# A change to a kernel

A Trainium2 kernel in Tile. Each change is traced through the code before it is run; then its result is given, and at the end why.

## The inputs

From the reference program:

~~~python
D_MODEL = 2048
BATCH = 1
SEQ = 256
DEPTH = 2
N_MIXERS = 2
N_FOX = (DEPTH + 1) // 2
N_SWA = DEPTH // 2
Q_BLOCK = 128
FOX_HEADS = 16
FOX_HEAD_DIM = D_MODEL // FOX_HEADS
FOX_WIDTH = FOX_HEADS * FOX_HEAD_DIM
SWA_HEAD_DIM = 64
SWA_Q_HEADS = D_MODEL // SWA_HEAD_DIM
SWA_KV_HEADS = SWA_Q_HEADS // 8
SWA_GROUP = SWA_Q_HEADS // SWA_KV_HEADS
SWA_WINDOW = 128
ROPE_THETA = 500000.0
ROPE_DIM = SWA_HEAD_DIM // 4
D_FF = 5632
CONV_WIDTH = 3
DEEPNORM_ALPHA = (2.0 * DEPTH) ** 0.25
DEEPNORM_BETA = (8.0 * DEPTH) ** -0.25
LN_EPS = 1e-5
ADA_SCALE = 0.2
MAX_POS_OFFSET = 4096
kernel_name = "hybrid_fox_swa_sink_convffn_deepnorm_adaln"
_drawn_inputs = setup_inputs
def setup_inputs(seed: int = 0) -> dict:
    key = jax.random.key(seed)
    ks = jax.random.split(key, 20)
    f32 = jnp.float32
    n = lambda k, shape, s: (jax.random.normal(k, shape, f32) * s)
    D = D_MODEL
    x = n(ks[0], (BATCH, SEQ, D), 1.0)
    c = n(ks[1], (BATCH, D), 1.0)
    offset = jax.random.randint(ks[2], (BATCH, 1), 0, MAX_POS_OFFSET, dtype=jnp.int32)
    positions = (offset + jnp.arange(SEQ, dtype=jnp.int32)[None, :]).astype(jnp.int32)
    fox_w_in = n(ks[3], (N_FOX, D, 3 * FOX_WIDTH + FOX_HEADS), D ** -0.5)
    fox_b_f = n(ks[4], (N_FOX, FOX_HEADS), 0.1)
    fox_w_o = n(ks[5], (N_FOX, FOX_WIDTH, D), FOX_WIDTH ** -0.5 * DEEPNORM_BETA)
    swa_w_in = n(ks[6], (N_SWA, D, (SWA_Q_HEADS + 2 * SWA_KV_HEADS) * SWA_HEAD_DIM), D ** -0.5)
    swa_sinks = n(ks[7], (N_SWA, SWA_Q_HEADS), 0.5)
    swa_w_o = n(ks[8], (N_SWA, SWA_Q_HEADS * SWA_HEAD_DIM, D), (SWA_Q_HEADS * SWA_HEAD_DIM) ** -0.5 * DEEPNORM_BETA)
    ada_w = n(ks[9], (DEPTH, D, 6 * D), ADA_SCALE * D ** -0.5)
    ada_b = n(ks[10], (DEPTH, 6 * D), 0.02)
    ffn_w_up = n(ks[11], (DEPTH, D, 2 * D_FF), D ** -0.5)
    ffn_conv_w = n(ks[12], (DEPTH, CONV_WIDTH, 2 * D_FF), CONV_WIDTH ** -0.5)
    ffn_conv_b = n(ks[13], (DEPTH, 2 * D_FF), 0.02)
    ffn_w_down = n(ks[14], (DEPTH, D_FF, D), D_FF ** -0.5 * DEEPNORM_BETA)
    ln_mix_g = 1.0 + n(ks[15], (DEPTH, D), 0.02)
    ln_mix_b = n(ks[16], (DEPTH, D), 0.02)
    ln_ffn_g = 1.0 + n(ks[17], (DEPTH, D), 0.02)
    ln_ffn_b = n(ks[18], (DEPTH, D), 0.02)
    return {"x": x, "c": c, "positions": positions,
            "fox_w_in": fox_w_in, "fox_b_f": fox_b_f, "fox_w_o": fox_w_o,
            "swa_w_in": swa_w_in, "swa_sinks": swa_sinks, "swa_w_o": swa_w_o,
            "ada_w": ada_w, "ada_b": ada_b,
            "ffn_w_up": ffn_w_up, "ffn_conv_w": ffn_conv_w, "ffn_conv_b": ffn_conv_b, "ffn_w_down": ffn_w_down,
            "ln_mix_g": ln_mix_g, "ln_mix_b": ln_mix_b, "ln_ffn_g": ln_ffn_g, "ln_ffn_b": ln_ffn_b}
def setup_inputs(seed=0):
    import zlib
    import numpy as np
    out = dict(_drawn_inputs(seed))
    spreads = {}
    factors = {'fox_b_f': 6.275, 'swa_sinks': 8.0, 'ada_b': 2.834, 'ffn_conv_b': 6.378}
    for name, (base, spread) in spreads.items():
        noise = np.random.default_rng([zlib.crc32(name.encode()), seed]).standard_normal(out[name].shape)
        drawn = base * np.exp(spread * noise) if base else spread * noise
        out[name] = __import__('jax').numpy.asarray(drawn.astype(out[name].dtype))
    for name, factor in factors.items():
        out[name] = (out[name] * factor).astype(out[name].dtype)
    return out
~~~

## The kernel

This version passes the check below. Parts that the changes do not touch are left out, as marked.

~~~python
import math
from contextlib import ExitStack
import numpy as np
import concourse.bass as bass
import concourse.tile as tile
from concourse import mybir
from concourse._compat import with_exitstack
F32 = mybir.dt.float32
F32R = mybir.dt.float32r
I32 = mybir.dt.int32
AF = mybir.ActivationFunctionType
ALU = mybir.AluOpType
AX = mybir.AxisListType
P = 128
D = 2048
S = 256
NT = S // P
KC = D // P
DEPTH = 2
FH = 16
FW = 2048
SQ = 32
SKV = 4
SG = SQ // SKV
DH2 = 64
DFF = 5632
CW = 3
ALPHA = (2.0 * DEPTH) ** 0.25
EPS = 1e-5
ROPE_DIM = 16
ROPE_THETA = 500000.0
NEG = -1.0e30
WB = 512
UK = 4
@with_exitstack
def hybrid_trunk(ctx: ExitStack, tc: tile.TileContext, a: dict, out: bass.AP):
    nc = tc.nc
    if []:
        ctx.enter_context(tc.manual_schedule(engines={getattr(mybir.EngineType, e) for e in []}))
    f32 = lambda t: t.bitcast(F32)
    cst = ctx.enter_context(tc.tile_pool(name="cst", bufs=1))
    wp = ctx.enter_context(tc.tile_pool(name="wp", bufs=10))
    hl = ctx.enter_context(tc.tile_pool(name="hl", bufs=4))
    gp = ctx.enter_context(tc.tile_pool(name="gp", bufs=24))
    tp = ctx.enter_context(tc.tile_pool(name="tp", bufs=4))
    sp = ctx.enter_context(tc.tile_pool(name="sp", bufs=4))
    psp = ctx.enter_context(tc.tile_pool(name="psp", bufs=8, space=bass.MemoryType.PSUM))
    def wtile(name="w"):
        return wp.tile([P, 2, WB], F32, tag="w", name=name)
    def gtile(name="g"):
        return gp.tile([P, 2, S], F32R, tag="g", name=name)
    def ttile(name="t"):
        return tp.tile([P, 2 * S], F32, tag="t", name=name)
    def bank(name="sm"):
        return psp.tile([P, 512], F32, tag="ps", name=name)
    def w_banks():
        return [bank("ws").rearrange("p (a s) -> p a s", a=2) for _ in range(2)]
    def x_banks():
        return [bank("xs") for _ in range(NT)]
    def mm(o, lhsT, rhs, start=False, stop=False, **kw):
        return nc.tensor.matmul(o, lhsT, rhs, start=start, stop=stop, **kw)
    def pin(ins, on=True):
        if on:
            tc.keep_in_program_order(ins)
    def split(h, l, src):
        nc.scalar.copy(h, src)
        nc.vector.tensor_tensor(l, src, f32(h), op=ALU.subtract)
    def split_v(h, l, src):
        nc.vector.tensor_copy(h, src)
        nc.vector.tensor_tensor(l, src, f32(h), op=ALU.subtract)
    rows0 = ttile("rows0").rearrange("p (a b) -> p a b", b=P)
    NADA = 6 * KC
# ... lines 73 to 75 left out
    ident = cst.tile([P, P], F32, name="ident")
# ... lines 77 to 79 left out
    ones = cst.tile([P, P], F32, name="ones")
    nc.gpsimd.memset(ones, 1.0)
    mask = cst.tile([P, 3, P], F32, name="mask")
# ... lines 83 to 87 left out
    sel = cst.tile([P, 2, FH], F32, name="sel")
# ... lines 89 to 93 left out
    x = cst.tile([P, NT, D], F32, name="x")
    csil = cst.tile([KC, P], F32, name="csil")
    nc.scalar.activation(csil, rows0[:KC, 0, :], AF.Silu)
    cact = cst.tile([P, KC], F32, name="cact")
# ... lines 98 to 100 left out
    acol = cst.tile([P, DEPTH, NADA], F32, name="acol")
# ... lines 102 to 104 left out
    NF = 2 * DFF // P
    HR = ROPE_DIM // 2
    lcol = cst.tile([P, 4, DEPTH, KC], F32, name="lcol")
    ccol = cst.tile([P, DEPTH, CW + 1, NF], F32, name="ccol")
    sink = cst.tile([P, SQ], F32, name="sink")
    nsink = cst.tile([P, SQ], F32, name="nsink")
    sint = cst.tile([P, NT, HR], F32, name="sint")
    cost = cst.tile([P, NT, HR], F32, name="cost")
    def columns():
        r = ttile("rows").rearrange("p (a b) -> p a b", b=P)
        for l in range(1, DEPTH):
            nc.gpsimd.dma_start(r[:NADA, l, :], adab[l])
        for q, nm in enumerate(("ln_mix_g", "ln_mix_b", "ln_ffn_g", "ln_ffn_b")):
            nc.gpsimd.dma_start(r[q * 32:(q + 1) * 32, 0, :], a[nm].rearrange("l (r p) -> (l r) p", p=P))
        yield
        for l in range(1, DEPTH):
            pt = bank()
            nc.tensor.transpose(pt[:, :NADA], r[:NADA, l, :], ident[:NADA, :NADA])
            yield
            nc.vector.tensor_copy(acol[:, l, :], pt[:, :NADA])
        pt = bank()
        nc.tensor.transpose(pt[:, :P], r[:, 0, :], ident)
        yield
        nc.vector.tensor_copy(lcol.rearrange("p a b c -> p (a b c)"), pt[:, :P])
        for l in range(DEPTH):
            r = ttile("rows").rearrange("p (a b) -> p a b", b=P)
            for j in range(CW):
                nc.gpsimd.dma_start(r[:NF, j, :], a["ffn_conv_w"][l, j].rearrange("(r p) -> r p", p=P))
            nc.gpsimd.dma_start(r[:NF, CW, :], a["ffn_conv_b"][l].rearrange("(r p) -> r p", p=P))
            yield
            pt = bank()
            for j in range(CW + 1):
                nc.tensor.transpose(pt[:, j * NF:(j + 1) * NF], r[:NF, j, :], ident[:NF, :NF])
            yield
            nc.vector.tensor_copy(ccol[:, l].rearrange("p a b -> p (a b)"), pt[:, :(CW + 1) * NF])
    def rotary():
        nc.gpsimd.dma_start(sink, a["swa_sinks"][0].partition_broadcast(P))
        posr = cst.tile([NT, P], I32, name="posr")
        nc.gpsimd.dma_start(posr, a["positions"].rearrange("b (t p) -> (b t) p", p=P))
        yield
        nc.vector.tensor_scalar_mul(nsink, sink, -1.0)
        posf = cst.tile([NT, P], F32, name="posf")
        nc.vector.tensor_copy(posf, posr)
        yield
        pt = bank()
        nc.tensor.transpose(pt[:, :NT], posf, ident[:NT, :NT])
        yield
        posc = cst.tile([P, NT], F32, name="posc")
        nc.vector.tensor_copy(posc, pt[:, :NT])
        inv = [float(np.float32(ROPE_THETA ** (-2.0 * i / ROPE_DIM))) for i in range(HR)]
        ang = cst.tile([P, NT, HR], F32, name="ang")
        for i in range(HR):
            nc.vector.tensor_scalar_mul(ang[:, :, i], posc, inv[i])
        nturn = cst.tile([P, NT, HR], F32, name="nturn")
        nint = cst.tile([P, NT, HR], I32, name="nint")
        nc.vector.tensor_scalar_mul(nturn, ang, 1.0 / (2.0 * math.pi))
        nc.vector.tensor_copy(nint, nturn)
        nc.vector.tensor_copy(nturn, nint)
        c1 = 6.28125
        c2 = float(np.float32(np.floor((2 * math.pi - c1) * 2 ** 21) / 2 ** 21))
        c3 = 2 * math.pi - c1 - c2
        for cc in (c1, c2, c3):
            nc.vector.scalar_tensor_tensor(ang, nturn, -cc, ang, op0=ALU.mult, op1=ALU.add)
        PI = float(np.nextafter(np.float32(math.pi), np.float32(0)))
        nc.vector.tensor_scalar(ang, ang, PI, -PI, op0=ALU.min, op1=ALU.max)
        nc.vector.scalar_tensor_tensor(nturn, ang, -1.0, ang, op0=ALU.mult, op1=ALU.max)
        nc.vector.tensor_scalar(nturn, nturn, -1.0, 0.5 * math.pi, op0=ALU.mult, op1=ALU.add)
        yield
        nc.scalar.activation(sint, ang, AF.Sin)
        nc.scalar.activation(cost, nturn, AF.Sin)
    feeds, post, work = [], [], []
    def then(fn):
        work.append(fn)
        if len(work) == 1 and not ahead[0]:
            settle()
    ahead = [0]
    def settle(left=0):
        while work and (ahead[0] > left or not left):
            f = work.pop(0)
            rest(f, *work)
            f()
    def rest(*items):
        n = 0
        for f in items:
            if f in residuals:
                residuals[f]()
                n += 1
            elif f in weights:
                n += 1
            if n > 2 - (items[0] not in weights):
                return
    residuals, weights = {}, set()
    def defer(gen):
        post.append(gen)
    def run_post():
        for g in list(post):
            if next(g, post) is post:
                post.remove(g)
    def flush():
        while post:
            run_post()
    def stream(wsrc, row0, col, ks, use):
        for kc in ks[::2]:
            r0 = (row0 + kc) * P
            w = wtile()
            pin(nc.sync.dma_start(w, wsrc[r0:r0 + 2 * P, col:col + WB].rearrange("(k p) f -> p k f", p=P)), False)
            h = hl.tile([P, 2, WB], F32R, tag="wh", name="wh")
            l = hl.tile([P, 2, WB], F32R, tag="wl", name="wl")
            pin(nc.scalar.copy(h, w), False)
            def go(kc=kc, h=h, l=l):
                ahead[0] -= 1
                run_post()
                use(kc, h, l)
                if feeds:
                    feeds.pop(0)()
                tick()
            def residual_(w=w, h=h, l=l, go=go):
                pin(nc.vector.tensor_tensor(l, w, f32(h), op=ALU.subtract), False)
                del residuals[go]
            ahead[0] += 1
            weights.add(go)
            residuals[go] = residual_
            work.append(go)
            settle(2)
    def x_mm(ps, kc, h, l, stat, last, first=0, ts=range(NT)):
        for t in ts:
            for i in range(2):
                xh, xl = stat(kc + i, t)
                mm(ps[t], xh, h[:, i, :], start=kc + i == first)
                mm(ps[t], xh, l[:, i, :])
                mm(ps[t], xl, h[:, i, :], stop=kc + i == last)
    def x_mm_end(ps, stat, nk, n):
        kept = []
        def use(kc, h, l):
            end = kc >= nk - 2 * n
            x_mm(ps, kc, h, l, stat, nk - 1, ts=(0,) if end else range(NT))
            if end:
                kept.append((kc, h, l))
            if kc + 2 >= nk:
                for e in kept:
                    x_mm(ps, *e, stat, nk - 1, ts=(1,))
        return use
    def w_mm(ps, kc, h, l, last=KC - 1, first=0):
        for i in range(2):
            for f in range(4):
                o = ps[f // 2][:, f % 2, :]
                wh, wl = h[:, i, f * P:(f + 1) * P], l[:, i, f * P:(f + 1) * P]
                mm(o, wh, hH[:, kc + i, :], start=kc + i == first and f % 2 == 0, skip_group_check=True)
                mm(o, wh, hL[:, kc + i, :], skip_group_check=True)
                mm(o, wl, hH[:, kc + i, :], stop=kc + i == last, skip_group_check=True)
    def x_stationary(wsrc, col, k0, nk, stat, end=0):
        ps = x_banks()
        use = x_mm_end(ps, stat, nk, end) if end else lambda kc, h, l: x_mm(ps, kc, h, l, stat, nk - 1)
        stream(wsrc, k0, col, list(range(nk)), use)
        return ps
    def w_stationary(wsrc, col):
        ps = w_banks()
        stream(wsrc, 0, col, list(range(KC)), lambda kc, h, l: w_mm(ps, kc, h, l))
        return ps
    bg = {"wait": [], "run": [], "n": 0, "at": 0, "gap": 1}
    def later(gens, lag=1):
        bg["wait"].extend((g, lag) for g in gens)
    def step():
        bg["n"] += 1
        for e in list(bg["run"]):
            e[1] += 1
            if e[1] % e[2] == 0 and next(e[0], bg) is bg:
                bg["run"].remove(e)
        if bg["wait"] and bg["n"] >= bg["at"]:
            g, lag = bg["wait"].pop(0)
            bg["at"] = bg["n"] + bg["gap"]
            if next(g, bg) is not bg:
                bg["run"].append([g, 0, lag])
    def drain():
        while bg["wait"] or bg["run"]:
            step()
    def tick():
        ada_tick()
        if not feeds:
            step()
# ... lines 285 to 288 left out
    held = []
    HELD = {(0,4):False,(1,4):False}
    def ada_vector(l, v):
        row = v % 3 == 2
        if (l, v) in HELD and HELD[l, v]:
            q = [cst.tile([P, 512], F32, tag=f"ha{i}", name="ha") for i in range(4)]
            part = lambda c, n: q[c // 512][:, c % 512:c % 512 + n]
            step_ = 512
        else:
            acc = cst.tile([P, D], F32, tag="acc", name="acc")
# ... lines 299 to 315 left out
        if row:
# ... lines 317 to 319 left out
            g = cst.tile([P, D], F32, tag="gate", name="gate")
# ... lines 321 to 327 left out
        ps = []
        def sums():
            ps.append(bank())
            for k in range(KC):
                pin(mm(ps[0][:, k:k + 1], part(k * P, P), ones[:, 0:1], start=True, stop=True))
        def finish():
            cv = cst.tile([P, KC], F32, tag=f"cv{v}", name="cv")
            pin(nc.vector.scalar_tensor_tensor(cv, ps[0][:, :KC], 1.0 if v % 3 else 0.0,
                                               acol[:, l, v * KC:(v + 1) * KC], op0=ALU.add, op1=ALU.add), True)
            cols[l, v] = cv
# ... lines 338 to 346 left out
    def release():
        for s_, _ in held:
            s_()
        for _, f_ in held:
            f_()
        held.clear()
        ada["held"] = False
    def ada_step():
        if ada["gen"] is None:
            if not ada_list or ada.get("held"):
                return
            ada["gen"] = ada_vector(*ada_list.pop(0))
        if next(ada["gen"], ada) is ada:
            ada["gen"] = None
    def ada_tick():
        ada["debt"] += ada["rate"]
        while ada["debt"] >= 1.0:
            ada["debt"] -= 1.0
            ada_step()
    def ada_need(l, v):
        while (l, v) not in cols and (l, v) not in gates and (l, v) not in ready_cols:
            ada_step()
    hH = cst.tile([P, KC, S], F32R, name="hH")
    hL = cst.tile([P, KC, S], F32R, name="hL")
    cst.tile([P, 24], F32, name="gap")
    def mod_turn(k, n=1):
        ps = [bank() for _ in range(n)]
        os = []
        for j in range(2):
            o = ps[j % n][:, j // n * S:(j // n + 1) * S]
            for t in range(NT):
                nc.tensor.transpose(o[:, t * P:(t + 1) * P], x[:, t, (k + j) * P:(k + j + 1) * P], ident)
            os.append(o)
        return os
    def mod_pair(G, B, k, ps, fast=False):
        tmp = ttile()
        if fast:
            for j in range(2):
                o = tmp[:, j * S:(j + 1) * S]
                g, b = G[:, k + j:k + j + 1], B[:, k + j:k + j + 1]
                nc.scalar.activation(hH[:, k + j, :], ps[j], AF.Identity, bias=b, scale=g)
                nc.vector.tensor_scalar(o, ps[j], g, b, op0=ALU.mult, op1=ALU.add)
                nc.vector.tensor_tensor(hL[:, k + j, :], o, f32(hH[:, k + j, :]), op=ALU.subtract)
            return
        nc.scalar.activation(tmp[:, :S], ps[0], AF.Identity, bias=B[:, k:k + 1], scale=G[:, k:k + 1])
        nc.vector.tensor_scalar(tmp[:, S:], ps[1], G[:, k + 1:k + 2], B[:, k + 1:k + 2],
                                op0=ALU.mult, op1=ALU.add)
        split(hH[:, k:k + 2, :], hL[:, k:k + 2, :], tmp.rearrange("p (j s) -> p j s", j=2))
    def hstat(kc, t):
        return hH[:, kc, t * P:(t + 1) * P], hL[:, kc, t * P:(t + 1) * P]
    def modulate(G, B, norm):
        def feed(k):
            if k % 4 == 0:
                norm(k // 4)
            mod_pair(G, B, k, mod_turn(k, 2), k < 4)
        feeds.extend([lambda k=k: feed(k) for k in range(0, KC, 2)])
        for _ in range(2):
            feeds.pop(0)()
    def opening(plan, proj):
        CB = 2 * P
        QK = 1024 // CB
        for v in range(2):
            cols[0, v] = cst.tile([P, KC], F32, tag=f"cv{v}", name="cv")
        def sums(cb, v, acc, ps):
            for kq in range(0, KC, QK):
                w = wp.tile([P, QK, CB], F32, tag="w", name="wo")
                nc.sync.dma_start(w, a["ada_w"][0, kq * P:(kq + QK) * P, v * D + cb * CB:v * D + (cb + 1) * CB]
                                  .rearrange("(k p) f -> p k f", p=P))
                for k in range(QK):
                    kc = kq + k
                    if kc % 8 >= 8 - 1:
                        for j in range(2):
                            c = 2 * v + j
                            mm(ps[:, c:c + 1], w[:, k, j * P:(j + 1) * P], cact[:, kc:kc + 1],
                               start=c == 0 and kc == 8 - 1, skip_group_check=True)
                    elif kc < 2:
                        nc.vector.tensor_scalar_mul(acc[:, v, k % 2, :], w[:, k, :], cact[:, kc:kc + 1])
                    else:
                        nc.vector.scalar_tensor_tensor(acc[:, v, k % 2, :], w[:, k, :], cact[:, kc:kc + 1],
                                                       acc[:, v, k % 2, :], op0=ALU.mult, op1=ALU.add)
                yield
        accs = cst.tile([P, D], F32, tag="acc", name="oacc").rearrange("p (c v q f) -> p c v q f", c=2, v=2, q=2)
        for cb, items in enumerate(plan):
            k = 2 * cb
            todo = [(*it, part) for it in items for part in range(3)]
            n = len(todo)
            if cb == D // CB:
                for it in todo:
                    proj(*it)
                break
            acc = accs[:, cb % 2]
            ps = bank("cps")
            steps = [g for v in range(2) for g in [sums(cb, v, acc, ps)] * (KC // QK)]
            for i, g in enumerate(steps):
                if i == 0 and cb % 2 == 0:
                    c = slice(cb * CB, (cb + 2) * CB)
                    nc.sync.dma_start(x[:, :, c], a["x"][0][:, c].rearrange("(t p) d -> p t d", p=P))
                next(g)
                while todo and n - len(todo) < (i + 1) * n // len(steps):
                    proj(*todo.pop(0))
            for c in range(4):
                for q in range(2):
                    mm(ps[:, c:c + 1], acc[:, c // 2, q, c % 2 * P:(c % 2 + 1) * P], ones[:, 0:1],
                       stop=q == 1, skip_group_check=True)
            tps = mod_turn(k)
            for v in range(2):
                nc.vector.scalar_tensor_tensor(cols[0, v][:, k:k + 2], ps[:, 2 * v:2 * v + 2], float(v),
                                               acol[:, 0, v * KC + k:v * KC + k + 2], op0=ALU.add, op1=ALU.add)
            mod_pair(cols[0, 1], cols[0, 0], k, tps)
    stats = cst.tile([P, NT, D // 512, nc.vector.BN_STATS_DIM], F32, name="stats")
    mhalf = cst.tile([P, 1], F32, name="mhalf")
    nc.gpsimd.memset(mhalf, -0.5)
    moments = [None] * NT
    def residual(ps, d, gate, last):
        for t in range(NT):
            tmp = ttile()
            nc.vector.tensor_tensor(tmp, ps[t], gate[:, d * 512:(d + 1) * 512], op=ALU.mult)
            xs = x[:, t, d * 512:(d + 1) * 512]
            nc.vector.tensor_tensor(xs, xs, tmp, op=ALU.add)
            if last:
                nc.vector.bn_stats(stats[:, t, d, :], xs)
                if d == D // 512 - 1:
                    mv = sp.tile([P, 2], F32, tag="mv", name="mv")
                    nc.vector.bn_aggr(mv, stats[:, t].rearrange("p a b -> p (a b)"))
                    rs = sp.tile([P, 2], F32, tag="rs", name="rs")
# ... lines 472 to 478 left out
    def normalise(d):
        for t in range(NT):
            mu, rs, nm = moments[t]
            xs = x[:, t, d * 512:(d + 1) * 512]
            if t == 0:
                nc.scalar.activation(xs, xs, AF.Identity, scale=rs, bias=nm)
            else:
                nc.vector.tensor_scalar(xs, xs, mu, rs, op0=ALU.subtract, op1=ALU.mult)
    def ln_rows(name, l):
        gb, bb = [], []
        for c in range(0, D, D // 2):
            for b, nm in ((gb, "_g"), (bb, "_b")):
                w = wtile("ln")
                nc.sync.dma_start(w.rearrange("p a f -> p (a f)"), a[name + nm][l, c:c + D // 2].partition_broadcast(P))
                b += [w[:, 0, :], w[:, 1, :]]
        return gb, bb
    def affine(name, l):
        gb, bb = ln_rows(name, l)
        yield
        for d in range(D // 512):
            c = slice(d * 512, (d + 1) * 512)
            for t in range(NT):
                pin(nc.vector.scalar_tensor_tensor(x[:, t, c], x[:, t, c], ALPHA, gb[d], op0=ALU.mult, op1=ALU.mult))
                pin(nc.vector.scalar_tensor_tensor(x[:, t, c], bb[d], ALPHA, x[:, t, c], op0=ALU.mult, op1=ALU.add))
                yield
    def scaled():
        for d in range(D // 512):
            nc.scalar.mul(x[:, :, d * 512:(d + 1) * 512], x[:, :, d * 512:(d + 1) * 512], ALPHA)
            yield
    def merged(l, v, lng, lnb, ll):
        sh, sc = cols[l, v], cols[l, v + 1]
        G = sp.tile([P, KC], F32, tag="G", name="G")
        B = sp.tile([P, KC], F32, tag="B", name="B")
        nc.vector.tensor_tensor(G, sc, lcol[:, lng, ll, :], op=ALU.mult)
        nc.vector.tensor_tensor(B, sc, lcol[:, lnb, ll, :], op=ALU.mult)
        nc.vector.tensor_tensor(B, B, sh, op=ALU.add)
        return G, B
    def probs(S_ps, skc=None, nskc=None):
        regs = ((0, P), (P, 3 * P))
        nm = sp.tile([P, 2], F32, tag="nm", name="nm")
        pr = f32(gtile("pr")).rearrange("p a b -> p (a b)")[:, :3 * P]
        ss = sp.tile([P, 2], F32, tag="ss", name="ss")
# ... lines 521 to 528 left out
        if skc is not None:
            es = sp.tile([P, 2], F32, tag="es", name="es")
# ... lines 531 to 536 left out
    def attend(scores, o_halves, rr, v, sinks=()):
        sps = bank("S")
        scores(sps)
        yield
        pr = probs(sps, *sinks)
        yield
        tps = bank("T")
        for b in range(3):
            nc.tensor.transpose(tps[:, b * P:(b + 1) * P], pr[:, b * P:(b + 1) * P], ident)
        pT = f32(gtile("pT")).rearrange("p a b -> p (a b)")[:, :3 * P]
        nc.scalar.copy(pT, tps[:, :3 * P])
        yield
        ops = bank("o")
        for b, (d0, s0, s1) in enumerate(((0, 0, 2 * P), (P, 2 * P, 3 * P))):
            mm(ops[:, d0:S], v(b), pT[:, s0:s1], start=b == 0, stop=b == 1, skip_group_check=True)
        oh, ol = o_halves()
        split(oh, ol, ops[rr, :S])
    def o_tile(kc):
        if kc >= KC - 4:
            return hH[:, kc, :], hL[:, kc, :]
        g = gtile("oT")
        return g[:, 0, :], g[:, 1, :]
    def out_proj(oT, full, w_o, l):
        def stat(kc, t):
            while kc not in full:
                step()
            return oT[kc][0][:, t * P:(t + 1) * P], oT[kc][1][:, t * P:(t + 1) * P]
        ps = {d: x_banks() for d in range(2)}
        def part(d, ks):
            use = x_mm_end(ps[d], stat, KC, 2) if d == D // WB - 1 else                 lambda kc, h, l_: x_mm(ps[d], kc, h, l_, stat, KC - 1)
            stream(w_o, 0, d * WB, ks, use)
        for i, ks in enumerate((range(0, 8), range(8, 12))):
            then(lambda i=i: ada.update(rate=((1.4,1.4,1.8,1.8), (0.9,)*4)[l][i]))
            for d in range(2):
                part(d, list(ks))
        then(lambda: ada_need(l, 2))
        for d in range(D // WB):
            if d < 2:
                part(d, list(range(12, KC)))
            else:
                then(lambda d=d: ada.update(rate=((1.4,1.4,1.8,1.8), (0.9,)*4)[l][d]))
                ps[d] = x_banks()
                part(d, list(range(KC)))
            then(lambda d=d: defer(residual(ps[d], d, gates[l, 2], True)))
        then(lambda: (flush(), ada.update(gate_free=True)))
    def fox(l, j):
        w_in, w_o = a["fox_w_in"][j], a["fox_w_o"][j]
        scale = float(P) ** -0.5
        A0, Bm = cst.tile([P, S], F32, name="A0"), gtile("Bm")[:, 0, :]
        bfc = cst.tile([P, 1], F32, name="bfc")
        nc.gpsimd.memset(bfc, 0.0)
        for b in range(4):
            nc.sync.dma_start(bfc[32 * b:32 * b + FH, :], a["fox_b_f"][j:j + 1].rearrange("l h -> h l"))
        wf = wp.tile([P, KC, FH], F32, tag="w", name="wf")
        nc.sync.dma_start(wf, w_in[:, 3 * FW:3 * FW + FH].rearrange("(k p) f -> p k f", p=P))
        fh, fl = ([gtile(n).rearrange("p a b -> p (a b)").rearrange("p (k f) -> p k f", f=P) for _ in range(4)]
                  for n in ("fh", "fl"))
        for q in range(4):
            nc.gpsimd.memset(f32(fh[q]), 0.0)
            nc.gpsimd.memset(f32(fl[q]), 0.0)
            src = wf[:, q * 4:(q + 1) * 4, :]
            for b in range(4):
                bs = slice(32 * b, 32 * b + FH)
                split_v(fh[q][:, :, bs], fl[q][:, :, bs], src)
        def forget():
            lg = bank("lg")
            for kc in range(KC):
                wh, wl = fh[kc // 4][:, kc % 4, :], fl[kc // 4][:, kc % 4, :]
                mm(lg[:, :S], wh, hH[:, kc, :], start=kc == 0)
                mm(lg[:, :S], wh, hL[:, kc, :])
                mm(lg[:, :S], wl, hH[:, kc, :], stop=kc == KC - 1)
            yield
            ze, cc = ttile("ze"), ttile("cc")
            z, e, cum = ze[:, :S], ze[:, S:], cc[:, :S]
            nc.vector.tensor_scalar_add(z, lg[:, :S], bfc)
            nc.vector.scalar_tensor_tensor(e, z, -1.0, z, op0=ALU.mult, op1=ALU.max)
            nc.scalar.activation(e, e, AF.Exp, scale=-1.0)
            nc.scalar.activation(e, e, AF.Ln, bias=1.0)
            yield
            nc.vector.scalar_tensor_tensor(z, z, 0.0, e, op0=ALU.min, op1=ALU.subtract)
            nc.gpsimd.memset(e, 1.0)
            nc.vector.tensor_tensor_scan(cum, e, z, 0.0, op0=ALU.mult, op1=ALU.add)
            cH = gtile("cH")[:, 0, :]
            nc.vector.tensor_copy(cH, cum)
            nc.vector.tensor_tensor(z, cum, f32(cH), op=ALU.subtract)
            nc.gpsimd.memset(A0, 0.0)
            nc.gpsimd.memset(f32(Bm), 1.0)
            nc.vector.tensor_copy(A0[64:64 + FH, :], f32(cH)[64:64 + FH, :])
            nc.vector.tensor_copy(A0[96:96 + FH, :], z[96:96 + FH, :])
            nc.vector.tensor_scalar_mul(Bm[0:FH, :], f32(cH)[0:FH, :], -1.0)
            nc.vector.tensor_scalar_mul(Bm[32:32 + FH, :], z[32:32 + FH, :], -1.0)
            ready.append(True)
        ready = []
        oT, full = {}, set()
        def evac_v(ps, V, then, old):
            for t in range(NT):
                v = f32(gtile("v")).rearrange("p a b -> p (a b)")
                if old:
                    nc.vector.tensor_tensor(v, ps[t], old[t], op=ALU.add)
                else:
                    nc.scalar.copy(v, ps[t])
                V.append(v)
                yield
            later(then, 2)
        def evac_qk(ps, part, qk, old):
            for b in range(2):
                src = ps[b]
                if old:
                    src = ttile("sum").rearrange("p (a s) -> p a s", a=2)
                    nc.vector.tensor_tensor(src, ps[b], old[b].rearrange("p (a s) -> p a s", a=2), op=ALU.add)
                th, tl = gtile("qh"), gtile("ql")
                if part == 0:
                    nc.scalar.mul(th, src, scale)
                    nc.vector.scalar_tensor_tensor(tl, src, scale, f32(th), op0=ALU.mult, op1=ALU.subtract)
                else:
                    split(th, tl, src)
                qk.append((th, tl))
                yield
        def head(blk, hh, q, k, V):
            h = blk * 4 + hh
            assert ready
            qh, ql = (i[:, hh % 2, :] for i in q[hh // 2])
            kh, kl = (i[:, hh % 2, :] for i in k[hh // 2])
            A = gtile("A")[:, 0, :]
            if True:
                nc.scalar.activation(A, A0, AF.Identity, scale=sel[:, 0, h:h + 1], bias=sel[:, 1, h:h + 1])
            else:
                nc.vector.tensor_scalar(A, A0, sel[:, 0, h:h + 1], sel[:, 1, h:h + 1],
                                        op0=ALU.mult, op1=ALU.add)
            yield
            def scores(sps):
                for r in range(2):
                    o = sps[:, r * P:(r + 1) * P + r * P]
                    qs = slice(r * P, (r + 1) * P)
                    ks = slice(0, (r + 1) * P)
                    mm(o, A[:, qs], Bm[:, ks], start=True, skip_group_check=True)
                    mm(o, qh[:, qs], kh[:, ks], skip_group_check=True)
                    mm(o, qh[:, qs], kl[:, ks], skip_group_check=True)
                    mm(o, ql[:, qs], kh[:, ks], stop=True, skip_group_check=True)
            def o_halves():
                oT[h] = o_tile(h)
                full.add(h)
                return oT[h]
            hs = slice(hh * P, (hh + 1) * P)
            yield from attend(scores, o_halves, slice(0, P), lambda b: V[b][:, hs])
        TC = KC // 2
        plan = [[], [(0, 0)], [(0, 1)], [(0, 2)], [(0, 3), (1, 0)], [(1, 1), (1, 2)], [(1, 3), (1, 4)], [(1, 5), (1, 6)], [(1, 7)]]
        done, banks, old = {}, {}, {}
        last = {}
        for items in plan:
            for blk, k2 in items:
                last[blk] = 2 * k2 + 1
        def first_block(blk, k2, part):
            if part == 0 and blk not in banks:
                def change():
                    for b, ps in banks.items():
                        if b not in old:
                            old[b] = []
                            for i, p in enumerate(ps):
                                g = [f32(gtile("part")).rearrange("p a b -> p (a b)") for _ in range(2)]
                                for gi, pi in zip(g, p):
                                    nc.scalar.copy(gi, pi if i == 2 else pi.rearrange("p a s -> p (a s)"))
                                old[b].append(g)
                    banks[blk] = w_banks(), w_banks(), x_banks()
                then(change)
            k = 2 * k2
            def use(kc, h, l):
                if part < 2:
                    w_mm(banks[blk][part], kc, h, l, last[blk])
                else:
                    x_mm(banks[blk][part], kc, h, l, hstat, last[blk])
            stream(w_in, 0, part * FW + blk * WB, [k, k + 1], use)
            done[blk] = k + 2
        opening(plan, first_block)
        settle()
        later([forget(), columns(), rotary(), scaled()])
        for blk, rate in zip((1,0,2,3), (.9,1.1,1.2,1.4)):
            then(lambda rate=rate: ada.update(rate=rate))
            q, k, V = [], [], []
            n = done.get(blk, 0)
            def more(part, banks_, mul):
                if n == KC:
                    return banks[blk][part]
                ps = banks_()
                stream(w_in, 0, part * FW + blk * WB, list(range(n, KC)), lambda kc, h, l: mul(ps, kc, h, l, n))
                return ps
            o = old.get(blk, [None] * 3)
            wm = lambda ps, kc, h, l, n: w_mm(ps, kc, h, l, first=n)
            pq = more(0, w_banks, wm)
            then(lambda ps=pq, q=q, o=o: defer(evac_qk(ps, 0, q, o[0])))
            pk = more(1, w_banks, wm)
            then(lambda ps=pk, k=k, o=o: defer(evac_qk(ps, 1, k, o[1])))
            pv = more(2, x_banks, lambda ps, kc, h, l, n: x_mm(ps, kc, h, l, hstat, KC - 1, first=n))
            then(lambda ps=pv, V=V, o=o, hs=[head(blk, hh, q, k, V) for hh in range(4)]: defer(evac_v(ps, V, hs, o[2])))
        out_proj(oT, full, w_o, l)
    def rope(t, buf, nh):
        t1, t2, t3 = (tp.tile([P, SG, HR], F32, tag=n, bufs=1, name=n)[:, :nh, :] for n in ("r1", "r2", "r3"))
        a1, a2 = buf[:, :, 0:HR], buf[:, :, HR:2 * HR]
        cs = cost[:, t:t + 1, :].broadcast_to([P, nh, HR])
        sn = sint[:, t:t + 1, :].broadcast_to([P, nh, HR])
        nc.vector.tensor_tensor(t1, a1, sn, op=ALU.mult)
        nc.vector.tensor_tensor(t2, a2, sn, op=ALU.mult)
        nc.vector.tensor_tensor(t3, a1, cs, op=ALU.mult)
        nc.vector.tensor_tensor(a2, a2, cs, op=ALU.mult)
        nc.vector.tensor_tensor(a1, t3, t2, op=ALU.subtract)
        nc.vector.tensor_tensor(a2, a2, t1, op=ALU.add)
    def swa(l, j):
        w_in, w_o = a["swa_w_in"][j], a["swa_w_o"][j]
        KOFF = SQ * DH2
        kT = [[gtile("kT") for _ in range(SKV // 2)] for _ in range(2)]
        Vg = wtile("V")
        V = [Vg[:, t, :(SKV + 2) * DH2] for t in range(NT)]
# ... lines 749 to 802 left out
            def scores(sps):
                for r in range(2):
                    o = sps[:, r * P:(r + 1) * P + r * P]
                    qs = slice(r * P, (r + 1) * P)
                    ks = slice(0, (r + 1) * P)
                    mm(o, q[:, qs], kh[:, ks], start=True, skip_group_check=True)
                    mm(o, q[:, qs], kl[:, ks], stop=True, skip_group_check=True)
            def o_halves():
                kc = h // 2
                if e % 2 == 0:
                    oT[kc] = o_tile(kc)
                else:
                    full.add(kc)
                return oT[kc][0][rr, :], oT[kc][1][rr, :]
            yield from attend(scores, o_halves, rr, lambda b: V[b][:, (g + 1 - e % 2) * DH2:(g + 3 - e % 2) * DH2],
                              (sink[:, h:h + 1], nsink[:, h:h + 1]))
        ps = x_stationary(w_in, KOFF, 0, KC, hstat)
# ... lines 820 to 826 left out
    def conv_ffn(l):
        w_up, w_dn = a["ffn_w_up"][l], a["ffn_w_down"][l]
        NB = DFF // WB
        cw = lambda j, f: ccol[:, l, j, f:f + 1]
        def conv(pf, f):
            u = tp.tile([P, S], F32, tag="u", bufs=3, name="u")
            nc.scalar.activation(u, pf, AF.Identity, bias=cw(CW, f), scale=cw(2, f))
            nc.vector.scalar_tensor_tensor(u[:, 1:], pf[:, :S - 1], cw(1, f), u[:, 1:],
                                           op0=ALU.mult, op1=ALU.add)
            nc.vector.scalar_tensor_tensor(u[:, 2:], pf[:, :S - 2], cw(0, f), u[:, 2:],
                                           op0=ALU.mult, op1=ALU.add)
            return u
        def evac(ps, f0, then):
            u = None
            for f in range(5):
                v = conv(ps[f // 2][:, f % 2, :], f0 + f) if f < 4 else None
                if u is not None:
                    then(f - 1, u)
                u = v
                yield
                yield
        def silu(sil):
            def f_(f, u):
                nc.scalar.activation(sil[f // 2][:, (f % 2) * S:(f % 2 + 1) * S], u, AF.Silu)
            return f_
        def gated(sil, gT):
            def f_(f, u):
                nc.vector.tensor_tensor(u, u, sil[f // 2][:, (f % 2) * S:(f % 2 + 1) * S], op=ALU.mult)
                g = gtile("gT")
                split(g[:, 0, :], g[:, 1, :], u)
                gT.append(g)
            return f_
# ... lines 859 to 868 left out
            def stat(kc, t, gT=gT):
                while kc >= len(gT):
                    run_post()
                return gT[kc][:, 0, t * P:(t + 1) * P], gT[kc][:, 1, t * P:(t + 1) * P]
            def ready(si=si):
                if si == 0:
                    drain()
                ada_need(l, 5)
                ada["rate"] = (0.6, 0.4)[l]
# ... lines 878 to 882 left out
    def between(l, v, g, b, name, ll):
        ada_need(l, v)
        ada_need(l, v + 1)
        release()
        modulate(*merged(l, v, g, b, ll), normalise)
        later([affine(name, ll)])
# ... lines 889 to 894 left out
        then(lambda l=l: between(l, 3, 0, 1, "ln_mix", l))
# ... lines 896 to 899 left out
    for t in range(NT):
        mu, rs, _ = moments[t]
        for d in range(D // 512):
            c = slice(d * 512, (d + 1) * 512)
            nc.vector.scalar_tensor_tensor(x[:, t, c], x[:, t, c], mu, gb[d], op0=ALU.subtract, op1=ALU.mult)
            nc.vector.scalar_tensor_tensor(x[:, t, c], x[:, t, c], rs, bb[d], op0=ALU.mult, op1=ALU.add)
            nc.sync.dma_start(ov[:, t, c], x[:, t, c])
_INS = ["x", "c", "positions", "fox_w_in", "fox_b_f", "fox_w_o", "swa_w_in", "swa_sinks", "swa_w_o",
        "ada_w", "ada_b", "ffn_w_up", "ffn_conv_w", "ffn_conv_b", "ffn_w_down",
        "ln_mix_g", "ln_mix_b", "ln_ffn_g", "ln_ffn_b"]
def kernel(**inputs):
    import numpy as _np
    import concourse.bacc as _bacc
    import concourse.tile as _tile
    from concourse import mybir as _mybir
    from concourse.bass_utils import run_bass_kernel_spmd as _run
    nc = _bacc.Bacc("TRN2", target_bir_lowering=False, num_devices=1)
    arrays, args = {}, {}
    for name in _INS:
        v = _np.ascontiguousarray(inputs[name])
        arrays[f"in_{name}_dram"] = v
        args[name] = nc.dram_tensor(f"in_{name}_dram", v.shape, _mybir.dt.from_np(v.dtype),
                                    kind="ExternalInput").ap()
    out = nc.dram_tensor("out_0_dram", (1, S, D), F32, kind="ExternalOutput").ap()
    with _tile.TileContext(nc) as tc:
        hybrid_trunk(tc, args, out)
    r = _run(nc, [arrays], core_ids=[0])
    return r.results[0]["out_0_dram"]
~~~

## The check

Each version is built for the chip and then run in the instruction-level simulator with its race detector on. The run must end, and the outputs must be finite and agree with the reference within bounds. A version can fail by a data race, a semaphore race, a deadlock, NaN or inf, wrong values, a read of memory that it has not written, or a refusal by the build. The simulator fills memory that was never written with NaN and refuses most reads of bytes that still belong to an earlier tile. Tile gives a tile its slot at its first write; tiles of one tag take their slots in the order in which the code first writes them, while other ready work may be reordered; a deadlock over slots is found when the kernel is built.

## Change 1, to the kernel above

~~~diff
--- before.py
+++ after.py
@@ -41,7 +41,7 @@
     cst = ctx.enter_context(tc.tile_pool(name="cst", bufs=1))
     wp = ctx.enter_context(tc.tile_pool(name="wp", bufs=10))
     hl = ctx.enter_context(tc.tile_pool(name="hl", bufs=4))
-    gp = ctx.enter_context(tc.tile_pool(name="gp", bufs=24))
+    gp = ctx.enter_context(tc.tile_pool(name="gp", bufs=31))
     tp = ctx.enter_context(tc.tile_pool(name="tp", bufs=4))
     sp = ctx.enter_context(tc.tile_pool(name="sp", bufs=4))
     psp = ctx.enter_context(tc.tile_pool(name="psp", bufs=8, space=bass.MemoryType.PSUM))
@@ -402,23 +402,24 @@
         feeds.extend([lambda k=k: feed(k) for k in range(0, KC, 2)])
         for _ in range(2):
             feeds.pop(0)()
-    def opening(plan, proj):
+    def opening(plan, proj, also):
         CB = 2 * P
         QK = 1024 // CB
         for v in range(2):
             cols[0, v] = cst.tile([P, KC], F32, tag=f"cv{v}", name="cv")
         def sums(cb, v, acc, ps):
+            pe = 8 - (3 if cb == 0 else 1)
             for kq in range(0, KC, QK):
                 w = wp.tile([P, QK, CB], F32, tag="w", name="wo")
                 nc.sync.dma_start(w, a["ada_w"][0, kq * P:(kq + QK) * P, v * D + cb * CB:v * D + (cb + 1) * CB]
                                   .rearrange("(k p) f -> p k f", p=P))
                 for k in range(QK):
                     kc = kq + k
-                    if kc % 8 >= 8 - 1:
+                    if kc % 8 >= pe:
                         for j in range(2):
                             c = 2 * v + j
                             mm(ps[:, c:c + 1], w[:, k, j * P:(j + 1) * P], cact[:, kc:kc + 1],
-                               start=c == 0 and kc == 8 - 1, skip_group_check=True)
+                               start=c == 0 and kc == pe, skip_group_check=True)
                     elif kc < 2:
                         nc.vector.tensor_scalar_mul(acc[:, v, k % 2, :], w[:, k, :], cact[:, kc:kc + 1])
                     else:
@@ -436,6 +437,7 @@
                 break
             acc = accs[:, cb % 2]
             ps = bank("cps")
+            also.get(cb, lambda: None)()
             steps = [g for v in range(2) for g in [sums(cb, v, acc, ps)] * (KC // QK)]
             for i, g in enumerate(steps):
                 if i == 0 and cb % 2 == 0:
@@ -584,24 +586,28 @@
         scale = float(P) ** -0.5
         A0, Bm = cst.tile([P, S], F32, name="A0"), gtile("Bm")[:, 0, :]
         bfc = cst.tile([P, 1], F32, name="bfc")
+        wf = cst.tile([P, KC, FH], F32, name="wf")
         nc.gpsimd.memset(bfc, 0.0)
-        for b in range(4):
-            nc.sync.dma_start(bfc[32 * b:32 * b + FH, :], a["fox_b_f"][j:j + 1].rearrange("l h -> h l"))
-        wf = wp.tile([P, KC, FH], F32, tag="w", name="wf")
-        nc.sync.dma_start(wf, w_in[:, 3 * FW:3 * FW + FH].rearrange("(k p) f -> p k f", p=P))
-        fh, fl = ([gtile(n).rearrange("p a b -> p (a b)").rearrange("p (k f) -> p k f", f=P) for _ in range(4)]
-                  for n in ("fh", "fl"))
-        for q in range(4):
-            nc.gpsimd.memset(f32(fh[q]), 0.0)
-            nc.gpsimd.memset(f32(fl[q]), 0.0)
-            src = wf[:, q * 4:(q + 1) * 4, :]
+        def forget_load():
             for b in range(4):
-                bs = slice(32 * b, 32 * b + FH)
-                split_v(fh[q][:, :, bs], fl[q][:, :, bs], src)
+                nc.sync.dma_start(bfc[32 * b:32 * b + FH, :], a["fox_b_f"][j:j + 1].rearrange("l h -> h l"))
+            nc.sync.dma_start(wf, w_in[:, 3 * FW:3 * FW + FH].rearrange("(k p) f -> p k f", p=P))
+        fh, fl = [], []
+        def forget_split():
+            KH = KC // 2
+            for q in range(2):
+                src = wf[:, q * KH:(q + 1) * KH, :].unsqueeze(2).broadcast_to([P, KH, P // FH, FH])
+                h = hl.tile([P, 2, WB], F32R, tag="wh", name="fh")
+                l = hl.tile([P, 2, WB], F32R, tag="wl", name="fl")
+                ho, lo = (i.rearrange("p a (k r f) -> p (a k) r f", r=P // FH, f=FH) for i in (h, l))
+                nc.scalar.copy(ho, src)
+                nc.vector.tensor_tensor(lo, src, f32(ho), op=ALU.subtract)
+                fh.append(h.rearrange("p a (k f) -> p (a k) f", f=P))
+                fl.append(l.rearrange("p a (k f) -> p (a k) f", f=P))
         def forget():
             lg = bank("lg")
             for kc in range(KC):
-                wh, wl = fh[kc // 4][:, kc % 4, :], fl[kc // 4][:, kc % 4, :]
+                wh, wl = fh[kc // 8][:, kc % 8, :], fl[kc // 8][:, kc % 8, :]
                 mm(lg[:, :S], wh, hH[:, kc, :], start=kc == 0)
                 mm(lg[:, :S], wh, hL[:, kc, :])
                 mm(lg[:, :S], wl, hH[:, kc, :], stop=kc == KC - 1)
@@ -629,22 +635,28 @@
         ready = []
         oT, full = {}, set()
         def evac_v(ps, V, then, old):
+            ps = ps()
             for t in range(NT):
-                v = f32(gtile("v")).rearrange("p a b -> p (a b)")
                 if old:
-                    nc.vector.tensor_tensor(v, ps[t], old[t], op=ALU.add)
+                    v = f32(old[t])
+                    nc.vector.tensor_tensor(v, ps[t], v, op=ALU.add)
                 else:
+                    v = f32(gtile("v")).rearrange("p a b -> p (a b)")
                     nc.scalar.copy(v, ps[t])
                 V.append(v)
                 yield
             later(then, 2)
         def evac_qk(ps, part, qk, old):
+            ps = ps()
             for b in range(2):
                 src = ps[b]
                 if old:
                     src = ttile("sum").rearrange("p (a s) -> p a s", a=2)
-                    nc.vector.tensor_tensor(src, ps[b], old[b].rearrange("p (a s) -> p a s", a=2), op=ALU.add)
-                th, tl = gtile("qh"), gtile("ql")
+                    th = old[b].rearrange("p (a s) -> p a s", a=2)
+                    nc.vector.tensor_tensor(src, ps[b], f32(th), op=ALU.add)
+                else:
+                    th = gtile("qh")
+                tl = gtile("ql")
                 if part == 0:
                     nc.scalar.mul(th, src, scale)
                     nc.vector.scalar_tensor_tensor(tl, src, scale, f32(th), op0=ALU.mult, op1=ALU.subtract)
@@ -680,47 +692,44 @@
             hs = slice(hh * P, (hh + 1) * P)
             yield from attend(scores, o_halves, slice(0, P), lambda b: V[b][:, hs])
         TC = KC // 2
-        plan = [[], [(0, 0)], [(0, 1)], [(0, 2)], [(0, 3), (1, 0)], [(1, 1), (1, 2)], [(1, 3), (1, 4)], [(1, 5), (1, 6)], [(1, 7)]]
-        done, banks, old = {}, {}, {}
-        last = {}
-        for items in plan:
-            for blk, k2 in items:
-                last[blk] = 2 * k2 + 1
+        plan = [[], [(3, 0), (2, 0)], [(2, 1), (1, 0)], [(1, 1), (1, 2)], [(1, 3), (0, 0)],
+                [(0, 1), (0, 2)], [(0, 3), (0, 4)], [(0, 5), (0, 6)], [(0, 7)]]
+        done, banks, old, first = {}, {}, {}, {}
+        items = [it for step_ in plan for it in step_]
+        until = {it: nxt is not None and nxt[0] != it[0] for it, nxt in zip(items, items[1:] + [None])}
         def first_block(blk, k2, part):
-            if part == 0 and blk not in banks:
-                def change():
-                    for b, ps in banks.items():
-                        if b not in old:
-                            old[b] = []
-                            for i, p in enumerate(ps):
-                                g = [f32(gtile("part")).rearrange("p a b -> p (a b)") for _ in range(2)]
-                                for gi, pi in zip(g, p):
-                                    nc.scalar.copy(gi, pi if i == 2 else pi.rearrange("p a s -> p (a s)"))
-                                old[b].append(g)
-                    banks[blk] = w_banks(), w_banks(), x_banks()
-                then(change)
             k = 2 * k2
             def use(kc, h, l):
-                if part < 2:
-                    w_mm(banks[blk][part], kc, h, l, last[blk])
-                else:
-                    x_mm(banks[blk][part], kc, h, l, hstat, last[blk])
+                if (blk, part) not in banks:
+                    banks[blk, part] = x_banks() if part == 2 else w_banks()
+                    first[blk, part] = k
+                ps, leaves = banks[blk, part], until[blk, k2]
+                args = (kc, h, l) if part < 2 else (kc, h, l, hstat)
+                (w_mm if part < 2 else x_mm)(ps, *args, k + 1 if leaves else KC - 1, first=first[blk, part])
+                if leaves:
+                    old[blk, part] = []
+                    for p in ps:
+                        g = gtile("part").rearrange("p a b -> p (a b)")
+                        nc.scalar.copy(f32(g), p if part == 2 else p.rearrange("p a s -> p (a s)"))
+                        old[blk, part].append(g)
+                    del banks[blk, part]
             stream(w_in, 0, part * FW + blk * WB, [k, k + 1], use)
             done[blk] = k + 2
-        opening(plan, first_block)
+        opening(plan, first_block, {6: forget_load})
         settle()
+        forget_split()
         later([forget(), columns(), rotary(), scaled()])
-        for blk, rate in zip((1,0,2,3), (.9,1.1,1.2,1.4)):
+        for blk, rate in zip(range(4), (1.0, 1.3, 1.5, 1.6)):
             then(lambda rate=rate: ada.update(rate=rate))
             q, k, V = [], [], []
             n = done.get(blk, 0)
-            def more(part, banks_, mul):
+            def more(part, banks_, mul, blk=blk, n=n):
                 if n == KC:
-                    return banks[blk][part]
+                    return lambda: banks[blk, part]
                 ps = banks_()
                 stream(w_in, 0, part * FW + blk * WB, list(range(n, KC)), lambda kc, h, l: mul(ps, kc, h, l, n))
-                return ps
-            o = old.get(blk, [None] * 3)
+                return lambda: ps
+            o = [old.get((blk, part)) for part in range(3)]
             wm = lambda ps, kc, h, l, n: w_mm(ps, kc, h, l, first=n)
             pq = more(0, w_banks, wm)
             then(lambda ps=pq, q=q, o=o: defer(evac_qk(ps, 0, q, o[0])))
@@ -913,7 +922,7 @@
     import concourse.tile as _tile
     from concourse import mybir as _mybir
     from concourse.bass_utils import run_bass_kernel_spmd as _run
-    nc = _bacc.Bacc("TRN2", target_bir_lowering=False, num_devices=1)
+    nc = _bacc.Bacc("TRN2", target_bir_lowering=False, num_devices=1, dynamic_dma_scratch_size=1024)
     arrays, args = {}, {}
     for name in _INS:
         v = _np.ascontiguousarray(inputs[name])
~~~

### Trace

1. The hunks, in order.
- `gp` bufs 24 → 31, tag "g", 2 KiB per slot per partition.
- `opening` gains `also`; for `cb == 0` TensorE takes more `kc` of `sums` (`pe = 5`), bank "cps".
- `also.get(cb)` issues `forget_load` at `cb == 6`.
- `wf` moves from `wp` to `cst`; `fh`, `fl` move from eight "g" tiles to two "wh" and two "wl" slots of `hl`, written through a broadcast source.
- `forget` indexes `kc // 8`, `kc % 8`.
- `evac_v`, `evac_qk` reuse the "part" tiles in place.
- New `plan`, banks per `(blk, part)`, "part" tiles stay F32R and are written through `f32(g)`.
- Block order 0..3, new rates; `more` returns lambdas.
- `dynamic_dma_scratch_size=1024`.

2. SBUF space. Growth per partition: 7 × 2048 = 14336 bytes for `gp`, 16 × 16 × 4 = 1024 bytes for `wf`, together 15360. The Trainium skill, SBUF — State Buffer, gives the descriptor scratch as 16 KiB; 16384 − 1024 = 15360. The growth equals the freed bytes exactly, so the margin is the one the passing version had. Whether 1024 bytes of ring serve the `nc.gpsimd.dma_start` calls in `columns` and `rotary` the Trainium skill does not say; those transfers have at most 128 rows of 512 bytes.

3. `sums` at `cb == 0`. VectorE takes kc 0–4 and 8–12; TensorE takes 5–7 and 13–15. `acc[:, v, 0]` and `acc[:, v, 1]` are first written at kc 0 and 1 under `kc < 2`. `start` is set at `c == 0 and kc == 5`, the first matmul in the bank. Columns 1–3 find cleared bits and overwrite; later ones add. The closing `ones` matmuls carry no start. All 16 kc are counted once.

4. Does a projection read `hH` before it is written? `mod_pair` at the end of step cb writes `hH[:, 2cb:2cb+2]`. An item `(blk, k2)` reads k = 2·k2, 2·k2+1 and needs k2 < cb. cb 1: k2 0, 0. cb 2: 1, 0. cb 4: 3, 0. cb 7: 5, 6. cb 8: 7. Every item satisfies it.

5. Accumulation groups. Item order: (3,0), (2,0), (2,1), (1,0)…(1,3), (0,0)…(0,7). `until` is true for (3,0), (2,1), (1,3). `done` = {3: 2, 2: 4, 1: 8, 0: 16}. For block 2: `first` 0, stop at k + 1 = 3 on the second item; `more` resumes with `first=n` = 4 in fresh banks and `old` is added. Block 0 runs to KC − 1 = 15 and `banks[0, part]` is kept. `settle()` empties `work` before `o = [old.get(...)]` is read, so all nine entries exist; block 0 gets three `None`.

6. PSUM slots, 8. During the opening one block holds 6 banks, plus "cps" and the `mod_turn` bank: 8. At a block change part p of the leaving block is copied out before part p of the next block allocates, because the three parts of an item are streamed in order. `settle(2)` lags two streams, which only delays both sides. The peak stays at 8.

7. "g" slots. Nine parts × 2 = 18 tiles live after the opening. `Bm` takes its slot at first write in `forget`. Block 0 adds qh, ql × 2 for q and k (8) and 2 for v: 28, `Bm` 29, `cH` 30 briefly. Heads need `A`, `pr`, `pT`, `oT` on top, and block 1 evacuation adds `ql` tiles before block 0 is freed. That approaches or passes 31; `probs` is partly left out, so the count cannot be closed. A deadlock over slots remains possible.

8. `hl` slots. `fh`, `fl` hold 2 of 4 slots of each tag until the 48 matmuls of `forget` run. Block 0 has n == KC and streams nothing. Block 1's streams write "wh" tiles 3 and 4; the third stream call makes `ahead` 3 and `settle(2)` runs the first `go`, whose `tick()` → `step()` starts `forget` and issues its matmuls. The third `h` copy needs a slot freed by matmuls that depend only on `fh`, `fl`, `hH`, `hL` or the first stream. `lg` needs a bank: block 0 holds 6, `pq` of block 1 takes 2; `run_post()` precedes and advances the three evacuations by one bank each, freeing three. The evacuation on ScalarE is traced after the waiting `h` copy, but the first stream's matmuls use the 2 free banks and release a "wh" slot by themselves.

9. `forget_split` shapes. `ho` is [P, (a k) = 8, r = 8, f = 16], matching `src` [P, 8, 8, 16]. All 1024 columns are written, so no memset is needed. Columns 16–31 and so on now hold copies instead of zeros; `lg` rows 0–15, 32–47, 64–79, 96–111 are unchanged, and only those are copied to `A0`, `Bm`. The other rows use `bfc` = 0 and stay finite. `wf` is loaded at cb 6, before the first read.

10. `head` asserts `ready`. The heads are queued by `later(then, 2)` behind `forget`, `columns`, `rotary`, `scaled`. With gap 1, `forget` starts at step 1 and ends at step 3; the first head starts no earlier than step 5. The assertion holds under the printed gap.

11. Who writes the bytes that the score matmul reads as F32R? `g = gtile("part")` is F32R and is written by `nc.scalar.copy(f32(g), ...)`, an unrounded fp32 write. In `evac_qk`, `th = old[b]`; `src` gets `ps[b] + f32(th)`; then `nc.scalar.mul(th, src, scale)` or `split(th, tl, src)` rewrites all 512 columns as F32R. `mm(o, qh[:, qs], kh[:, ks])` then reads this tile as float32r. The values read are the rounded ones, and Tile orders the read of `f32(th)` before the overwrite. The tile does, however, now have one fp32-typed writer and a float32r matmul reader. In the passing lines, such a mix occurs only with memsets of 0.0 and 1.0 (`f32(Bm)`, `f32(fh[q])`, `f32(fl[q])`); "part" tiles were fp32 throughout. Whether the build demands that every writer of a float32r matmul operand rounds, the Trainium skill does not say. The last writer is the rounding one, which is what the data flow shows.

12. `evac_v` in place: `v = f32(old[t])`, output equals second input exactly, one PSUM input. `mm(ops, v(b), pT)` stays fp32 on both sides. Full overlap of a two-source op is elementwise safe.

13. Weighing. Values, indices, PSUM flags and space balance on the printed lines. Two risks stay open, both at build: the fp32 write `nc.scalar.copy(f32(g), ...)` into a tile later fed to a float32r matmul, and the "g" slot count near 31. The first is a fixed property of the code, present for blocks 1–3 on every schedule, and is the one new mix of operand types: a computed, unrounded ScalarE output sharing a tile with a float32r operand. The rewriting line `nc.scalar.mul(th, src, scale)` closes it for values only. The forecast is a refusal by the build over that operand, with a pass as the near alternative and a slot deadlock third.

Verdict before the run: the build refuses it (chance of passing: 42 in 100).

### Result

The version deadlocked.

~~~text
DeadlockException: Deadlock detected!
Tile A_2352 (needed by I-2353, InstActivation from kernel.py::674) is waiting for a slot of tag 'g' of pool 'gp' (bufs=31); all of that tag's slots are held by Bm_132, part_1021, part_1023, part_1068, part_1070, part_1096, part_1098, part_292, part_294, part_341, part_343, part_371, part_373, part_544, part_546, part_591, part_593, part_619, part_621, qh_1998, qh_2002, qh_2093, qh_2097, ql_1999, ql_2003, ql_2094, ql_2098, ql_2245, ql_2294, v_2006, v_2101.
Tile wh_2559 (needed by I-2561, InstTensorCopy from kernel.py::213) is waiting for a slot of tag 'wh' (without tag= or offset=, a tile's tag is its name) of pool 'hl' (bufs=4); all of that tag's slots are held by wh_2358, wh_2414, wh_2463, wh_2509.
Tile w_2680 (needed by I-2681, InstDMACopy from kernel.py::210) is waiting for a slot of tag 'w' (without tag= or offset=, a tile's tag is its name) of pool 'wp' (bufs=10); all of that tag's slots are held by w_2557, w_2594, w_2631, wa_2484, wa_2530, wa_2533, wa_2575, wa_2612, wa_2662, wa_2665.
If the tiles on a line above must be live at the same time, raise bufs= for their tag or give some of them another tag.
  line 933, in kernel: with _tile.TileContext(nc) as tc:
~~~

## Trying a fix

Step 7 found this fault. The 31 holders are `Bm`, 18 `part`, 4 `qh`, 6 `ql` and 2 `v`; ql_2245 and ql_2294 belong to block 1. Block 0's A_2352 finds none free, and only its heads free `qh`. Leaving (3, 0) out of `plan` removes six holders.

~~~diff
--- before.py
+++ after.py
@@ -693,5 +693,5 @@
             yield from attend(scores, o_halves, slice(0, P), lambda b: V[b][:, hs])
         TC = KC // 2
-        plan = [[], [(3, 0), (2, 0)], [(2, 1), (1, 0)], [(1, 1), (1, 2)], [(1, 3), (0, 0)],
+        plan = [[], [(2, 0)], [(2, 1), (1, 0)], [(1, 1), (1, 2)], [(1, 3), (0, 0)],
                 [(0, 1), (0, 2)], [(0, 3), (0, 4)], [(0, 5), (0, 6)], [(0, 7)]]
         done, banks, old, first = {}, {}, {}, {}
~~~

At A_2352 the holders become 25 of 31, leaving six for `A`, `pr`, `pT`, `oT` and the next `ql` tiles; two heads' scores free four more. Block 3 then streams from k 0 and allocates fresh tiles, as in the passing version. No space is added. Still open are the smaller descriptor scratch and the unrounded writer of float32r tiles, both possibly hidden by this deadlock, and `hl` slots held by `fh` and `fl`. Chance of passing: 72 in 100.

The patched version was refused by the build.

~~~text
DOES NOT COMPILE: [INTERNAL_ERROR] [NCC_INLA001] Unhandled exception with message: === BIR verification failed ===
Reason: Instruction output is consumed by FP32r matmult I-2755 but is not rounded to FP32r
Instruction: I-973
Opcode: TensorCopy
Instruction Source: (TensorCopy: I-973)Source Kernel "kernel:"File "kernel.py",line 713
Output index: 0
Argument AP:
Access Pattern: [[512,128],[1,512]]
Offset: 0
Memory Location: {part_972}@SB<0,199168>(128x2048)#Internal DebugInfo: <part_972||[128, 2, 256]>
[cut]
~~~

### A second try, on top of the first

The slot deadlock is gone, and a fault that it hid now shows. The message, cut at its end, names part_972, written by TensorCopy I-973 at line 713 and consumed by FP32r matmul I-2755. That fits step 11: `nc.scalar.copy(f32(g), ...)` writes unrounded fp32; `th = old[b].rearrange(...)` then reuses the tile as `th`, which the score matmuls read as float32r. The later rounding write does not excuse the first writer. The change's reuse in `evac_qk` set it off. The repair must give the rounded operand a tile of its own. Rounding the partial copy instead would drop low bits from the sum. `evac_v` has the same reuse, but its `v` is read as fp32 beside fp32 `pT`, so it needs no mending.

~~~diff
--- before.py
+++ after.py
@@ -653,9 +653,6 @@
                 if old:
                     src = ttile("sum").rearrange("p (a s) -> p a s", a=2)
-                    th = old[b].rearrange("p (a s) -> p a s", a=2)
-                    nc.vector.tensor_tensor(src, ps[b], f32(th), op=ALU.add)
-                else:
-                    th = gtile("qh")
-                tl = gtile("ql")
+                    nc.vector.tensor_tensor(src, ps[b], f32(old[b].rearrange("p (a s) -> p a s", a=2)), op=ALU.add)
+                th, tl = gtile("qh"), gtile("ql")
                 if part == 0:
                     nc.scalar.mul(th, src, scale)
~~~

Every `qh` tile is now written only by the rounding copy or multiply, and no `part` tile feeds a float32r matmul. The add is the last reader of a q or k `part` tile and is traced before `gtile("qh")`, so the new tile replaces the freed one: the slot count stays at the level that just built, with a short wait added. SBUF does not grow. Later build checks, the 1024-byte scratch and the race check have yet to be passed. Chance of passing: 82 in 100.

The patched version passed the check.

The last run confirms both mends together; it ran in the simulator, not on a chip. The patch cures both faults: fewer "g" tiles are parked, and each `qh` tile is written only by instructions that round. It gives up item (3, 0), so block 3's first two k chunks are no longer projected in the opening. The first patch did not build, as the second try's "the level that just built" has it; but with in-place reuse and the shorter `plan` it got past the slots and reached the verifier. No other printed place needs the mend.

## Why change 1 failed

Two rules decide. Live tiles of a tag must fit its `bufs` at every first write, up to the one whose reader frees the rest. And a computed output written into a tile that a float32r matmul consumes must be rounded; a later rounding write over the same tile does not excuse an earlier one. The memset of `f32(Bm)` to 1.0 stands in the versions that pass and is not refused. The first comes from slot allocation, the second from the build's verifier.

Before the change only block 0 was parked, in 6 "part" tiles against 24 slots, and "part" tiles were fp32 throughout, while `qh` tiles were written by rounding instructions alone.

On a chip. The build stops while the instructions are being ordered, so no program exists and nothing reaches a chip.

The trace in hindsight. Step 7 held the first fault and left it open: "`probs` is partly left out, so the count cannot be closed." The printed lines close it: 29 tiles, two `ql` of block 1, then `gtile("A")`, which comes before `probs`.

Step 11 held the second fault and then leaned on the last writer, "which is what the data flow shows"; the build refused the earlier, unrounded copy all the same. Step 13 ranked that refusal first. It was real, but the deadlock is found earlier, while the instructions are being ordered, and hid it until the first try. A deadlock ranked third was therefore the result, and a pass was out of reach either way.

Step 2's 15360 bytes recount correctly. Step 8 is loose: `more` calls `stream` once, and `settle(2)` first runs a `go` at the third trip of its loop.

To carry over. When a change parks more partial results in a shared tag or reuses them in place, add up the live tiles in trace order up to the last allocation that the consumer needs before it frees them, including those of the next block's evacuation. Then list every writer of each reused tile, not just the last, against the operand type its matmul demands.
